# A change to a kernel

A Trainium2 kernel in raw Bass. Each change is traced through the code before it is run; then its result is given, and at the end why.

## The inputs

From the reference program:

~~~python
D_MODEL = 2048
BATCH = 1
SEQ = 1024
DEPTH = 2
CHUNK = 64
WINDOW = 128
WINDOW_CHUNKS = WINDOW // CHUNK
HEAD_DIM = 64
N_Q_HEADS = 16
N_KV_HEADS = 2
Q_PER_KV = N_Q_HEADS // N_KV_HEADS
D_ATTN = N_Q_HEADS * HEAD_DIM
D_KV = N_KV_HEADS * HEAD_DIM
D_RNN = 1024
N_RNN_BLOCKS = 16
RNN_BLOCK = D_RNN // N_RNN_BLOCKS
D_MIX = D_ATTN + D_RNN
D_IN = D_ATTN + 2 * D_KV + D_ATTN + D_RNN + D_RNN
CONV_WIDTH = 4
LRU_C = 8.0
ROPE_THETA = 10000.0
EPS = 1e-6
NEG_INF = -1e30
kernel_name = "hymba_swa_sink_rglru_hybrid"
_drawn_inputs = setup_inputs
def setup_inputs(seed: int = 0) -> dict:
    key = jax.random.key(seed)
    ks = jax.random.split(key, 16)
    f32 = jnp.float32
    x = jax.random.normal(ks[0], (BATCH, SEQ, D_MODEL), f32)
    norm_gain = 1.0 + 0.01 * jax.random.normal(ks[1], (DEPTH, D_MODEL), f32)
    w_in = jax.random.normal(ks[2], (DEPTH, D_MODEL, D_IN), f32) * D_MODEL ** -0.5
    conv_w = jax.random.normal(ks[3], (DEPTH, CONV_WIDTH, D_RNN), f32) * CONV_WIDTH ** -0.5
    conv_b = 0.01 * jax.random.normal(ks[4], (DEPTH, D_RNN), f32)
    w_rgate = jax.random.normal(ks[5], (DEPTH, N_RNN_BLOCKS, RNN_BLOCK, RNN_BLOCK), f32) * RNN_BLOCK ** -0.5
    b_rgate = 0.01 * jax.random.normal(ks[6], (DEPTH, D_RNN), f32)
    w_igate = jax.random.normal(ks[7], (DEPTH, N_RNN_BLOCKS, RNN_BLOCK, RNN_BLOCK), f32) * RNN_BLOCK ** -0.5
    b_igate = 0.01 * jax.random.normal(ks[8], (DEPTH, D_RNN), f32)
    a_c = jax.random.uniform(ks[9], (DEPTH, D_RNN), f32, minval=0.9, maxval=0.999)
    a0 = a_c ** (1.0 / LRU_C)
    lru_param = jnp.log(a0) - jnp.log1p(-a0)
    sinks = jax.random.normal(ks[10], (DEPTH, N_Q_HEADS), f32)
    w_out = jax.random.normal(ks[11], (DEPTH, D_MIX, D_MODEL), f32) * D_MIX ** -0.5
    final_gain = 1.0 + 0.01 * jax.random.normal(ks[12], (D_MODEL,), f32)
    return {"x": x, "norm_gain": norm_gain, "w_in": w_in, "conv_w": conv_w, "conv_b": conv_b,
            "w_rgate": w_rgate, "b_rgate": b_rgate, "w_igate": w_igate, "b_igate": b_igate,
            "lru_param": lru_param, "sinks": sinks, "w_out": w_out, "final_gain": final_gain}
def setup_inputs(seed=0):
    import zlib
    import numpy as np
    out = dict(_drawn_inputs(seed))
    spreads = {}
    factors = {'norm_gain': 8.0,
     'b_rgate': 8.0,
     'b_igate': 8.0,
     'sinks': 8.0,
     'final_gain': 33.621,
     'conv_b': 3.488}
    for name, (base, spread) in spreads.items():
        noise = np.random.default_rng([zlib.crc32(name.encode()), seed]).standard_normal(out[name].shape)
        drawn = base * np.exp(spread * noise) if base else spread * noise
        out[name] = __import__('jax').numpy.asarray(drawn.astype(out[name].dtype))
    for name, factor in factors.items():
        out[name] = (out[name] * factor).astype(out[name].dtype)
    return out
~~~

## The kernel

This version passes the check below. Parts that the changes do not touch are left out, as marked.

~~~python
from contextlib import ExitStack
import numpy as np
import concourse.bass as bass
from concourse import mybir
F32 = mybir.dt.float32
F32R = mybir.dt.float32r
ALU = mybir.AluOpType
ACT = mybir.ActivationFunctionType
AX_X = mybir.AxisListType.X
P = 128
DEPTH = 2
D = 2048
SEQ = 1024
TOK = 512
HALVES = SEQ // TOK
HD = 64
CH = 64
NCH = TOK // CH
KT = D // P
AT = 8
RT = 8
NKV = 2
TPK = AT // NKV
CW = 4
GW = 256
KU = 2
UPG = KT // KU
PG = 17
OG = 8
SLOTS = (PG + OG) * UPG
RING = 6
AHEAD = 3
X_FIRST = 4
HT = TOK // 2
FIN = [(2 * i + m, c) for i in range(KT // 8) for c in range(HT // P) for m in range(2)]
NF = len(FIN)
STORES_A = ((0, 4), (4, 8), (8, 12), (12, 16))
STORES_F = ((0, 2), (2, 4), (4, 6), (6, 7), (7, 8))
STORES_W = ((0, 4), (4, 8), (8, 12), (12, 16))
NS = 14
LAST = HALVES - 1
SQ_AT = [0, 0, 1, 2, 2, 3, 4, 4, 5, 6, 6, 7, 8, 8, 9, 10]
XH_AT = [0, 0, 0, 0, 1, 1, 3, 3, 4, 5, 6, 7, 8, 8, 9, 10]
SETUP_AT = 20
GRING = 2
EPS = 1e-6
NEG = -1e30
O0 = PG * UPG
TILES = 2 * (PG + OG)
GROUPS = [("kv", 0), *(("q", g) for g in range(4)), ("xr", 0), ("ga", 0), ("xr", 1), ("gr", 0), ("ga", 1),
          ("xr", 2), ("gr", 1), ("xr", 3), ("ga", 2), ("ga", 3), ("gr", 2), ("gr", 3),
          *(("o", g) for g in range(OG))]
STREAM = [(g, j) for j in range(5) for g in range(2)] + [(g, j) for g in range(2) for j in range(5, UPG)]
# ... lines 54 to 61 stand in the diff
JS = {"in": (0, 1, 4, 5), "out": (0, 1, 2, 3)}
LEAD = ((0, 0, 0, None), (1, 0, 1, 1), (3, 1, 1, 0), (2, 1, 0, 2))
LATE_OF = ((4, 0, 0, None), (5, 0, 1, None), (6, 1, 0, 3))
A11, S2, S3, S1, A12, S4, A22, A21 = range(8)
WHOLE = {A11: 0, A12: 1, A21: 2, A22: 3}
SUMS = {S1: 0, S3: 1, S2: 2, S4: 3}
def zone_of(g):
    return "in" if g < PG else "out"
BUILT = [sorted({g for h in range(HALVES) for g in SEVEN[h, l]}) for l in range(DEPTH)]
BLOCKS = (0, 2, 1, 3)
def beats_of(h, l, g):
    mine, ahead = g in SEVEN[h, l], g + 1 in SEVEN[h, l]
    blocks = g in BUILT[l] and zone_of(g) == "in"
    p = [("plain", g, j) for j in range(UPG) if not (mine or blocks) or j not in JS[zone_of(g)]]
    a = [("lead", g + 1, b) for b in range(4)]
    t = [("late", g, b) for b in range(3)]
    if blocks and not mine:
        p = [("block", g, b) for b in BLOCKS] + p
    if mine and ahead:
        return [t[:2], p[:1], p[1:2], p[2:3], a[:2], a[2:], t[2:], p[3:]]
    if mine:
        return [t[:1], t[1:2], p[:1], t[2:], p[1:2], [], p[2:3], p[3:]]
    if ahead:
        return [p[:1], p[1:2], p[2:3], p[3:4], [p[4], a[0]], [p[5], a[1]], a[2:], p[6:]]
    return [[n] for n in p]
def key_of(l, kind, g, j):
    what = {"lead": LEAD, "late": LATE_OF}[kind][j][0] if kind in ("lead", "late") else None
    if kind == "plain":
        return ("plain", l, g, j)
    if kind == "block":
        return ("block", l, g, j)
    return ("block", l, g, WHOLE[what]) if what in WHOLE else ("sum", l, g, SUMS[what])
UNIT, BEAT, CUM = [], {}, {}
for at in ((h, l, s) for h in range(HALVES) for l in range(DEPTH) for s in range(SLOTS)):
    h, l, s = at
    new = [("plain", *STREAM[s])] if s < 2 * UPG else beats_of(h, l, s // UPG)[s % UPG]
    BEAT[at] = list(range(len(UNIT), len(UNIT) + len(new)))
    UNIT += [(h, l, *n) for n in new]
    CUM[at] = len(UNIT)
TOTAL = len(UNIT)
FIRST_PLAIN, TOUCHED = {}, {}
for n, (h, l, kind, g, j) in enumerate(UNIT):
    if kind == "plain":
        FIRST_PLAIN.setdefault((h, l, g), n)
    TOUCHED.setdefault((h, l, g), n)
def sums_at(h, l, g):
    return UPG * (g - 1) + (6 if g - 1 in SEVEN[h, l] else 7)
def half_sum_at(h, l, g):
    return UPG * (g - 1) + (5 if g - 1 in SEVEN[h, l] else 6)
def tiles_read(kind, g, j):
    if kind == "plain":
        return {KU * j, KU * j + 1}
    if kind == "block":
        return {KU * i + j % 2 for i in JS[zone_of(g)]}
    if (kind, j) == ("lead", 0):
        return {KU * i for i in JS[zone_of(g)]}
    return {KU * i + 1 for i in JS[zone_of(g)]} if kind == "late" and j < 2 else set()
def after(test):
    return 1 + max(n for n, unit in enumerate(UNIT) if test(*unit))
READ = {(h, l, zone, k): after(lambda *u: u[:2] == (h, l) and zone_of(u[3]) == zone and k in tiles_read(*u[2:]))
        for h in range(HALVES) for l in range(DEPTH) for zone in JS for k in range(KT)}
OWN = {(h, l, g): after(lambda *u: u[:2] == (h, l) and u[3] == g and u[2] != "lead")
       for h in range(HALVES) for l in range(DEPTH) for g in range(PG + OG)}
LED = [(h, l, g) for h in range(HALVES) for l in range(DEPTH) for g in SEVEN[h, l]]
LED_AT = [[after(lambda *u: u == (h, l, "lead", g, b)) for h, l, g in LED] for b in range(4)]
ZONES = [(h, l, zone) for h in range(HALVES) for l in range(DEPTH) for zone in JS
         if any(zone_of(g) == zone for g in SEVEN[h, l])]
TURNED = {at: after(lambda *u: u[:2] == at[:2] and zone_of(u[3]) == at[2] and u[2] != "plain") for at in ZONES}
BATCH = [(l, g, 1 + (g + 1 in BUILT[l])) for l in range(DEPTH) for g in BUILT[l]
         if (g - max([0] + [n + 1 for n in range(g) if n not in BUILT[l]])) % 2 == 0]
BATCH.sort(key=lambda batch: batch[1] < PG)
# ... lines 133 to 139 stand in the diff
STORED = sorted(CUT_AT.values())
SPLIT = [n for n in range(TOTAL + UPG - RING) if n not in READY]
SPLIT_NO = {n: i + 1 for i, n in enumerate(SPLIT)}
X_BACK = [(h, l) for h in range(HALVES) for l in range(DEPTH) if l == 0 or (h, l, "in") in ZONES]
def stores_through(n):
    return sum(m % RING == n % RING for m in STORED if m <= n)
def tile_of(what, t):
    return 2 * GROUPS.index((what, t // 2)) + t % 2
def slot_of(what, t):
    return STREAM.index((GROUPS.index((what, t // 2)), UPG - 1)) + 1
SS = (12, 2)
# ... lines 151 to 157 stand in the diff
VAL = [v + 14 for v in VISIT[:NP]]
SB = 32
KB = (CH + TOK) // SB
WB = P // SB
V_AT = (20, VISIT[NP // 2 - 1] + 2)
XR_EV = [[slot_of("xr", j) + (6, 2)[h] * (j % 2) for j in range(RT)] for h in range(HALVES)]
R0 = [slot_of("xr", j) + 8 * (j % 2) for j in range(RT)]
MS = 129
TAB_LD = 70
T_AT = {(h, l, "out"): (126, 128, 136, 143) for h in range(HALVES) for l in range(DEPTH)}
T_AT.update({(1, 0, "in"): (25, 33, 41, 49), (1, 1, "in"): (6, 7, 9, 11)})
T_ORDER = {(h, l, "out"): (0, 1, 2, 3) for h in range(HALVES) for l in range(DEPTH)}
T_ORDER.update({(h, l, "in"): ((2, 0, 3, 1), (0, 1, 2, 3))[l] for h in range(HALVES) for l in range(DEPTH)})
T_ROOM = (1, 3, 0, 2)
HI_PART = {"in": (0, 0, 0, 1), "out": (0, 0, 0, 0)}
SPILL = (1, 3, 0, 2)
# ... lines 174 to 180 stand in the diff
GATES = [(what, 2 * g + m) for what, g in GROUPS if what in ("ga", "gr") for m in range(2)]
G0 = [slot_of(*gate) + 2 * (gate[1] % 2) for gate in GATES]
G1 = [max(G0[n] + 2, R0[t] + 14 if what == "gr" else VISIT[NP // 2 * (t // TPK + 1) + 1] + 4 + t % 2)
      for n, (what, t) in enumerate(GATES)]
G1_ORDER = sorted(range(len(GATES)), key=lambda n: (G1[n], n))
EV_K, EV_V = 0, 1
C_GAIN, C_SINK, C_CW, C_CB, C_BR, C_BI, C_LAM, NPAR = 0, 16, 24, 56, 64, 72, 80, 88
def build(nc, xt, w, blocks, gates, par, fgain, cossin, ident, out):
    with ExitStack() as ctx:
        def sb(name, shape, dt=F32):
            return ctx.enter_context(nc.sbuf_tensor(name, [P, *shape], dt))
        def over(name, at, shape, dt=F32R):
            return nc.alloc_sbuf_tensor_at(name, [P, *shape], dt, offset=at)
        def sem(name):
            return ctx.enter_context(nc.semaphore(name))
        operand = sb("operand", [KT, 2, TOK], F32R)
        x = sb("x", [KT, TOK])
        x_end = nc.sbuf_base
        mixed = sb("mixed", [KT, TOK])
        mixed_end = nc.sbuf_base
        q = sb("q", [NKV, TOK // SB, TPK, SB])
        q_end = nc.sbuf_base
        wcut = sb("wcut", [RING, 2, KU * GW], F32R)
        wall = over("wall", nc.sbuf_base - 4 * RING * 2 * KU * GW, [RING, 2, KU * GW], F32)
        kboth = sb("kboth", [NKV, CH + TOK])
        vfeat = sb("vfeat", [CH + TOK])
        vturn = sb("vturn", [CH + TOK])
        tab = sb("tab", [2, TOK])
        xcut = sb("xcut", [2, TOK], F32R)
        rstd = sb("rstd", [TOK])
        gy = sb("gy", [2, TOK])
        gt = sb("gt", [TOK])
        prob = sb("prob", [2, 2, 2, P])
        probT = sb("probT", [2, 2, 2, P])
        xr = sb("xr", [CW - 1 + TOK])
        xc = sb("xc", [TOK])
        sqr = sb("sqr", [2, TOK])
        mu = sb("mu", [TOK])
        acc = sb("acc", [TOK])
        gw = sb("gw", [GRING, 2, P])
        gwcut = sb("gwcut", [2, 2, P], F32R)
        khist = sb("khist", [DEPTH, CH])
        vhist = sb("vhist", [DEPTH, CH])
        chist = sb("chist", [DEPTH, RT, CW - 1])
        hlast = sb("hlast", [DEPTH, RT])
        pars = sb("pars", [DEPTH, NPAR])
        fg = sb("fg", [KT])
        lead_u = sb("lead_u", [HT])
        lead_v = sb("lead_v", [HT])
# ... lines 230 to 275 left out
        unit_done = sem("unit_done")
# ... lines 277 to 290 left out
        shift_done = sem("shift_done")
# ... lines 292 to 314 left out
        q_done = sem("q_done")
# ... lines 316 to 353 left out
        block = ctx.enter_context(nc.Block())
# ... lines 355 to 365 left out
        def at_t(h, l, zone, n):
            return NPAIR * ZONES.index((h, l, zone)) + n + 1
        def source(n):
            h, l, kind, g, j = UNIT[n]
            if kind == "plain":
                return w[l, g, j]
            if kind == "block":
                return blocks[j, l, g].rearrange("r (q c) -> (r q) c", c=TOK)
            what = (LEAD if kind == "lead" else LATE_OF)[j][0]
            if what in WHOLE:
                return blocks[WHOLE[what], l, g].rearrange("r (q c) -> (r q) c", c=TOK)
# ... lines 377 to 381 left out
        def per_layer(h, l, count, n):
            return h * (DEPTH * count) + (l * count + n)
# ... lines 384 to 393 left out
        @block.sync
        def _(sp_):
# ... lines 396 to 401 left out
            def w_load(n):
                at = n if n < TOTAL else n - UPG
                h, l, kind, g, j = UNIT[at]
                what = {"lead": LEAD, "late": LATE_OF}[kind][j][0] if kind in ("lead", "late") else None
                if what in SUMS:
                    sp_.wait_ge(built[what], 32 * (batch_of(l, g) + 1))
                if n in READY:
                    from_n = CUT_AT[key_of(l, kind, g, j)]
                    sp_.wait_ge(cut_out[from_n % RING], 16 * stores_through(from_n))
                    sp_.dma_start(wcut[:, n % RING, :, :].rearrange("p a c -> p (a c)").bitcast(F32),
                                  cuts[KEYS.index(key_of(l, kind, g, j))]).then_inc(w_in[n % RING], 16)
# ... lines 413 to 427 left out
            for h in range(HALVES):
                for l in range(DEPTH):
                    for s in range(SLOTS):
                        for u in BEAT[h, l, s]:
# ... lines 432 to 436 left out
                            if u + 2 in STORED:
                                sp_.wait_ge(w_lo, SPLIT_NO[u + 2])
                                sp_.dma_start(cuts[KEYS.index(key_of(l, *UNIT[u + 2][2:]))],
                                              wcut[:, (u + 2) % RING, :, :].rearrange("p a c -> p (a c)").bitcast(F32)
                                              ).then_inc(cut_out[(u + 2) % RING], 16)
                        if l == 0 and s in (4, TAB_LD):
                            sp_.wait_ge(q_done, per_layer(h, s // TAB_LD, AT, 1))
# ... lines 444 to 468 left out
                        if s + 8 in R0:
                            j = R0.index(s + 8)
# ... lines 471 to 481 left out
                        if l == 1 and s == O0 + (OG - 1) * UPG + 4 and h < LAST:
# ... lines 483 to 485 left out
            for n in range(TOTAL, TOTAL + UPG - RING):
# ... lines 487 to 500 left out
        @block.gpsimd
        def _(pool):
# ... lines 503 to 508 left out
            def copy(to, batch, what):
                l, g, size = BATCH[batch]
                src = (blocks[WHOLE[what], l, g:g + size] if what in WHOLE else sums[SUMS[what], l, g:g + size])
                pool.dma_start(sums[SUMS[to], l, g:g + size].rearrange("g r e -> (g r) e"),
                               src.rearrange("g r e -> (g r) e")).then_inc(built[to], 16)
            def add(to, batch, what):
                l, g, size = BATCH[batch]
                pool.dma_start(sums[SUMS[to], l, g:g + size].rearrange("g r e -> (g r) e"),
                               blocks[WHOLE[what], l, g:g + size].rearrange("g r e -> (g r) e"),
                               accum_op=ALU.add, max_dma_last_dim=4 * 4 * TOK).then_inc(built[to], 16)
            pool.wait_ge(unit_done, START_SUMS)
            for n in range(len(BATCH) + 1):
# ... lines 521 to 523 left out
                if n in OPENS:
                    pool.wait_ge(built[S4], 32 * n - 16)
                    add(S4, n - 1, A12)
                    pool.wait_ge(unit_done, at_unit(*OPENS[n]))
                if now:
                    copy(S1, n, A21)
# ... lines 530 to 533 left out
                    add(S3, n, A21)
                if before and n not in OPENS:
# ... lines 536 to 546 left out
        @block.tensor
        def _(pe):
# ... lines 549 to 553 left out
            def next_bank(n):
                h, l, kind, g, j = UNIT[n]
                if n > 0 and UNIT[n - 1][:2] == (h, l) and j == 0 and n == TOUCHED[h, l, g] and (kind == "lead" or (kind in ("plain", "block")
                                                                                     and g not in SEVEN[h, l])):
                    pe.wait_ge(evac, h * (DEPTH * TILES) + (l * TILES + 2 * g + 2))
            def unit(n):
                h, l, kind, g, j = UNIT[n]
                if n == BEAT[h, l, 0][0]:
                    pe.wait_ge(evac, h * (DEPTH * TILES) + (l * TILES + 2))
                if g in SEVEN[h, l] and kind == "late" and j == 0:
                    pe.wait_ge(lead_done, 3 * LED.index((h, l, g)) + 1)
                if g in SEVEN[h, l] and kind == "plain" and n == FIRST_PLAIN[h, l, g]:
                    pe.wait_ge(lead_back, LED.index((h, l, g)) + 1)
# ... lines 567 to 570 left out
                if kind in ("plain", "block"):
# ... lines 572 to 575 left out
            def whole(n):
                h, l, kind, g, j = UNIT[n]
                if kind == "plain":
                    parts = [(KU * j + kk, m, kk * GW + m * P) for kk in range(KU) for m in range(2)]
                else:
                    parts = [(KU * pair + j % 2, j // 2, P * i) for i, pair in enumerate(JS[zone_of(g)])]
# ... lines 582 to 592 left out
            def halved(n):
                h, l, kind, g, j = UNIT[n]
                zone = zone_of(g)
                what, m, half, t = (LEAD if kind == "lead" else LATE_OF)[j]
                if t is not None and g == next(i for i in SEVEN[h, l] if zone_of(i) == zone):
                    pe.wait_ge(xsum_lo, at_t(h, l, zone, NPAIR - 1))
                for i, pair in enumerate(JS[zone]):
                    for p, (a, b) in enumerate(((0, 0), (0, 1), (1, 0))):
                        if t is None:
                            src = operand[:, KU * pair + (kind == "late"), b, HT * half:HT * half + HT]
# ... lines 603 to 606 left out
                        last = pe.matmul(bank_of(l, 2 * g + m)[:, HT * half:HT * half + HT],
                                         wcut[:, n % RING, a, P * i:P * i + P], src,
                                         start=(kind == "lead" and j % 2 == 0 and (i, p) == (0, 0)),
                                         stop=(kind == "lead" and (i, p) == (NPAIR - 1, 2)), skip_group_check=True)
                return last
            def half_unit(i, half, tiles=(0, 1)):
                j = (i + (UPG - RING) * half) % UPG
                slot = (TOTAL + j - (UPG if half == 0 or j >= UPG - RING else 0)) % RING
                if (half == 0 or i >= RING) and 0 in tiles:
                    pe.wait_ge(w_lo, SPLIT_NO[TOTAL + i - (RING if half else UPG)])
                elif i == 0:
                    pe.wait_ge(evac, at_evac(LAST, DEPTH - 1, TILES - 3))
                for kk in range(KU):
                    k = KU * j + kk
                    for m in tiles:
                        c = kk * GW + m * P
                        for n, (a, b) in enumerate(((0, 0), (0, 1), (1, 0))):
                            last = pe.matmul(last_bank(half, m)[:, 0:HT], wcut[:, slot, a, c:c + P],
                                             operand[:, k, b, HT * half:HT * half + HT],
                                             start=(i == 0 and kk == 0 and n == 0),
                                             stop=(i == UPG - 1 and kk == KU - 1 and n == 2))
                if half == 0 or i < RING or i == UPG - 1:
# ... lines 629 to 661 left out
            def scores(h, l, p):
# ... lines 663 to 666 left out
                if 2 * p % NCH == 0:
                    pe.wait_ge(q_done, per_layer(h, l, AT, TPK * (kv + 1)) + 1)
# ... lines 669 to 719 left out
            for h in range(HALVES):
                for l in range(DEPTH):
                    for s in range(SLOTS):
                        if h == LAST and l == DEPTH - 1 and s >= SLOTS - UPG:
                            half_unit(s - (SLOTS - UPG), 0)
# ... lines 725 to 733 left out
                        if s in VAL:
                            values(h, l, VAL.index(s))
                        if s in VISIT[:NP]:
                            scores(h, l, VISIT.index(s))
# ... lines 738 to 740 left out
            for i in range(UPG - 2):
# ... lines 742 to 744 left out
            for m in range(2):
                for i in range(UPG - 2, UPG):
# ... lines 747 to 780 left out
        @block.scalar
        def _(act):
# ... lines 783 to 787 left out
            def xsum_cut_hi(h, l, zone, n):
                i = T_ORDER[h, l, zone][n]
                act.wait_ge(xsum_done, at_t(h, l, zone, n))
                if zone == "out" and i >= 2:
                    act.wait_ge(op_lo, at_op(h, l, 1, AT + RT // 2 * (i - 1) - 1))
                act.activation(xsum[zone][i][:, HI_PART[zone][i], :, :], xraw[zone][i][:, :, :],
                               ACT.Copy).then_inc(xsum_hi, 1)
            def lead_copy_out(h, l, g):
                n = LED.index((h, l, g))
# ... lines 797 to 800 left out
            def lead_copy_back(h, l, g):
                n = LED.index((h, l, g))
# ... lines 803 to 814 left out
            def mixed_hi(h, l, k):
                n = GATES.index(("ga", k) if k < AT else ("gr", k - AT))
                act.wait_ge(mixed_done, per_layer(h, l, KT, G1_ORDER.index(n) + 1))
# ... lines 818 to 853 left out
            def shift(h, l, n, tile):
# ... lines 855 to 857 left out
                if n > 1:
                    act.wait_ge(q_done, per_layer(h, l, AT, n - 1) + 1)
                for quad in range(4):
                    src, dst = 32 * quad, 32 * (quad ^ 1)
                    act.activation(gy[dst:dst + 32, 1, :], bank_of(l, tile)[src:src + 32, :],
                                   ACT.Copy).then_inc(shift_done, 1)
# ... lines 864 to 969 left out
            for h in range(HALVES):
                for l in range(DEPTH):
                    for s in range(SLOTS):
# ... lines 973 to 979 left out
                        for zone in JS:
                            if (h, l, zone) in ZONES:
                                for n in range(NPAIR):
                                    if s - 1 == T_AT[h, l, zone][n]:
                                        xsum_cut_hi(h, l, zone, n)
                        for p in range(NP):
                            if s == VAL[p] + 1:
                                attn_out(h, l, p)
                        for j in range(RT):
                            if s in (R0[j] + 6, R0[j] + 8):
                                gate_out(h, l, j, (s - R0[j] - 6) // 2)
                        if h == 0 and l == 0 and s == R0[0]:
                            act.wait_ge(dve_set, 4)
                        if h > 0 and l == 0 and s == 0:
                            for k in (KT - 2, KT - 1):
                                square(h - 1, DEPTH, k)
                            for k in (KT - 2, KT - 1):
                                gain(h - 1, k)
                        if h > 0 and l == 0 and s == SS_OUT - 1:
                            squares_hi(h - 1, DEPTH)
                        if h > 0 and l == 0 and s == SS_OUT + 1:
                            root(h - 1, DEPTH)
                        for k in range(X_EARLY if h else X_FIRST, KT):
                            if l == 0 and s == XH_AT[k]:
                                x_hi(h, 0, k)
                        for k in range(X_EARLY if h else 0, KT):
                            if l == 0 and s == SQ_AT[k]:
                                square(h, 0, k)
                        if l == 1 and s == 0:
                            for k in (KT - 2, KT - 1):
                                square(h, 1, k)
                        for k in range(X_EARLY, KT):
                            if l == 1 and s == (k - X_EARLY) // 2:
                                x_hi(h, 1, k)
                        if h == 0 and l == 0 and s == SS[0]:
                            act.wait_ge(par_in, 16)
                            act.activation(eps[:, 1:2], eps[:, 0:1], ACT.Sqrt)
                        if h == 0 and l == 0 and s == SS[l] - 1:
                            act.wait_ge(pool_set, 3)
                            act.activation(ones_r[:, :], ones[:, :], ACT.Copy)
                        if s == SS[l] - 1:
                            squares_hi(h, l)
                        if s == SS[l] + 1:
                            root(h, l)
                        if h == 0 and l == 0 and s == SETUP_AT - 1:
                            decay_setup()
                        if s == KV_EV:
                            raw_value(h, l)
                            shift(h, l, 0, EV_K)
# ... lines 1029 to 1036 stand in the diff
                                spread_values(h, l, kv, s - V_AT[kv])
                        if s - 3 in R0:
                            conv_hi(h, l, R0.index(s - 3))
                        if s - 1 in G0:
                            gate_tanh(h, l, G0.index(s - 1))
                        for p in range(NP):
                            for i in range(2):
                                if s == VISIT[p] + 4 + i:
                                    exponent(h, l, p, i)
                        for j in range(RT):
                            if s == R0[j] + 2:
                                gate_weights_hi(h, l, j)
                            if s == R0[j] + 10:
                                rnn_a(h, l, j)
                        for k in range(KT):
                            if s == (MS + k // 2 if k < KT - 2 else MS + 10 + 2 * (k % 2)):
                                mixed_hi(h, l, k)
                            if s == XS + k // 2 and k < X_EARLY and (l == 0 or h < LAST):
                                x_hi(h, l + 1, k)
                            if l == 1 and h < LAST and k < X_EARLY and s == XQ + 2 * k:
                                early_square(h, k)
                        for j in range(RT):
                            if s == R0[j] + 12:
                                rnn_mult(h, l, j)
                        for g in range(OG - 1):
                            late = LATE if g == OG - 2 and l == DEPTH - 1 and h == LAST else 0
                            if s == O0 + UPG * (g + 1) + late:
                                for k in (2 * g, 2 * g + 1):
                                    square(h, l + 1, k)
                                for k in (2 * g, 2 * g + 1):
                                    if l == 1:
                                        gain(h, k)
                        for g in SEVEN[h, l]:
                            if s == sums_at(h, l, g):
                                lead_copy_back(h, l, g)
                        for u in BEAT[h, l, s][1:]:
                            if u + AHEAD < TOTAL and u + AHEAD not in READY:
                                weight_hi(u + AHEAD)
                                act.wait_ge(w_hi, SPLIT_NO[u + AHEAD])
            act.activation(eps[:, 1:2], eps[:, 0:1], ACT.Sqrt)
            def last_square(half, k):
                act.wait_ge(fin_res, 2 * half + k % 2 + 1)
                if half == 0:
                    act.wait_ge(acc_done, at_acc(LAST, DEPTH * KT + k - 1))
                part = slice(HT * half, HT * half + HT)
                act.activation(sqr[:, k % 2, part], x[:, k, part], ACT.Square).then_inc(fin_sq, 1)
            for k in (KT - 2, KT - 1):
                last_square(0, k)
            weight_hi(TOTAL)
# ... lines 1086 to 1088 left out
            for i in range(1, UPG - RING):
# ... lines 1090 to 1099 left out
        @block.vector
        def _(dve):
# ... lines 1102 to 1119 left out
            def operand_sums(h, l, zone, n):
# ... lines 1121 to 1146 left out
                dve.wait_ge(mixed_done, per_layer(h, l, KT, max(G1_ORDER.index(GATES.index(("ga", k)))
# ... lines 1148 to 1150 left out
                if i >= 2:
                    dve.wait_ge(op_lo, at_op(h, l, 1, AT + RT // 2 * (i - 1) - 1))
# ... lines 1153 to 1162 left out
            def lead_half_sum(h, l, g):
                n = LED.index((h, l, g))
                dve.wait_ge(lead_copy, n + 1)
                dve.tensor_tensor(lead_u[:, :], lead_u[:, :], bank_of(l, 2 * g)[:, HT:TOK], ALU.subtract).then_inc(lead_half, 1)
            def lead_sums(h, l, g):
                n = LED.index((h, l, g))
# ... lines 1169 to 1173 left out
                dve.tensor_tensor(first[:, HT:TOK], second[:, HT:TOK], lead_u[:, :], ALU.add).then_inc(lead_done, 1)
                dve.tensor_tensor(lead_v[:, :], second[:, 0:HT], lead_u[:, :], ALU.subtract).then_inc(lead_done, 1)
                dve.wait_ge(lead_done, 3 * n + 2)
                dve.tensor_tensor(second[:, HT:TOK], lead_v[:, :], second[:, HT:TOK], ALU.subtract).then_inc(lead_done, 1)
            def x_lo(h, l, k):
                dve.wait_ge(op_hi, at_op(h, l, 0, k))
                src, gain = (x if l == 1 else mixed), l % DEPTH
                dve.scalar_tensor_tensor(operand[:, k, 1, :], src[:, k, :], pars[:, gain, C_GAIN + k:C_GAIN + k + 1],
                                         operand[:, k, 0, :].bitcast(F32), ALU.mult, ALU.subtract).then_inc(op_lo, 1)
            def mixed_lo(h, l, k):
                dve.wait_ge(op_hi, at_op(h, l, 1, k))
                dve.tensor_tensor(operand[:, k, 1, :], mixed[:, k, :], operand[:, k, 0, :].bitcast(F32),
                                  ALU.subtract).then_inc(op_lo, 1)
            def add_square(h, n, k):
                i = n * KT + k
                dve.wait_ge(sq_done, at_sq(h, i + 1))
                if h > 0 and n == 0 and k == X_EARLY:
                    dve.wait_ge(early_acc, h * (X_EARLY - 1))
                    dve.wait_ge(ss_done, 3 * h)
                    ins = dve.tensor_tensor(acc[:, :], gt[:, :], sqr[:, k % 2, :], ALU.add)
                elif k == 0:
                    if h or n:
                        dve.wait_ge(ss_done, h * 3 + n)
                    ins = dve.tensor_copy(acc[:, :], sqr[:, 0, :])
                else:
                    dve.wait_ge(acc_done, at_acc(h, i))
                    ins = dve.tensor_tensor(acc[:, :], acc[:, :], sqr[:, k % 2, :], ALU.add)
                ins.then_inc(acc_done, 1)
            def squares_lo(h, n):
                dve.wait_ge(ss_hi, 3 * h + n + 1)
                dve.tensor_tensor(xcut[:, 1, :], acc[:, :], xcut[:, 0, :].bitcast(F32), ALU.subtract).then_inc(ss_lo, 1)
            def add_early_square(h, k):
                dve.wait_ge(early_sq, h * X_EARLY + (k + 1))
                if k > 1:
                    dve.wait_ge(early_acc, h * (X_EARLY - 1) + (k - 1))
                dve.tensor_tensor(gt[:, :], gt[:, :], gy[:, k % 2, :], ALU.add).then_inc(early_acc, 1)
            def reciprocal_root(h, n):
                dve.wait_ge(root_done, h * 3 + n + 1)
                if n == DEPTH:
                    dve.reciprocal(rout[:, :], rout[:, :]).then_inc(rout_done, 1)
                else:
                    dve.reciprocal(rstd[:, :], rstd[:, :]).then_inc(rstd_done, 1)
                    dve.wait_ge(rstd_done, h * DEPTH + n + 1)
            def scale_out(h, k):
                dve.wait_ge(rout_done, h + 1)
                dve.wait_ge(gained, h * KT + k + 1)
                dve.tensor_tensor(x[:, k, :], x[:, k, :], rout[:, :], ALU.mult).then_inc(scaled, 1)
            def tables(h, l):
                dve.wait_ge(tab_in, per_layer(h, l, 32, 32))
                dve.tensor_tensor(tab[:, 0, :], tab[:, 0, :], rstd[:, :], ALU.mult)
                mark(dve.tensor_tensor(tab[:, 1, :], tab[:, 1, :], rstd[:, :], ALU.mult))
            def rope(h, l, n, tile):
                dve.tensor_tensor(gy[:, 0, :], bank_of(l, tile)[:, :], tab[:, 0, :], ALU.mult)
                dve.wait_ge(shift_done, per_layer(h, l, 4 * (AT + 1), 4 * n + 4))
                dve.tensor_tensor(gy[:, 1, :], gy[:, 1, :], tab[:, 1, :], ALU.mult).then_inc(evac, 1)
                dve.wait_ge(evac, at_evac(h, l, tile))
            def group_done(h, l, tile):
                dve.wait_ge(unit_done, OWN[h, l, tile // 2])
            def keys(h, l):
                dve.wait_ge(evac, at_evac(h, l, EV_K))
                mark(dve.tensor_tensor(gy[:, 0, :], gy[:, 0, :], tab[:, 0, :], ALU.mult))
                mark(dve.tensor_tensor(gy[:, 1, :], gy[:, 1, :], tab[:, 1, :], ALU.mult))
                dve.wait_ge(s_done, per_layer(h, l, NP, 1))
                for kv in range(NKV):
                    a = HD * kv
                    dve.tensor_copy(kboth[a:a + HD, kv, 0:CH], khist[a:a + HD, l, :]).then_inc(k_done, 1)
                    dve.tensor_tensor(kboth[a:a + HD, kv, CH:CH + TOK], gy[a:a + HD, 0, :],
                                      gy[a:a + HD, 1, :], ALU.add).then_inc(k_done, 1)
            def vals(h, l):
                dve.wait_ge(evac, at_evac(h, l, EV_V))
                dve.tensor_copy(vfeat[:, 0:CH], vhist[:, l, :]).then_inc(k_done, 1)
                dve.tensor_tensor(vfeat[:, CH:CH + TOK], vfeat[:, CH:CH + TOK], rstd[:, :],
                                  ALU.mult).then_inc(k_done, 1)
            def keep_last_chunk(h, l):
                dve.wait_ge(k_done, per_layer(h, l, 6, 6))
                dve.wait_ge(cross_done, per_layer(h, l, 2, 2))
                for kv in range(NKV):
                    a = HD * kv
                    dve.tensor_copy(khist[a:a + HD, l, :], kboth[a:a + HD, kv, TOK:TOK + CH])
                dve.tensor_copy(vhist[:, l, :], vfeat[:, TOK:TOK + CH])
            def turn_values(h, l):
                dve.wait_ge(k_done, per_layer(h, l, 6, 6))
                if h or l:
                    dve.wait_ge(vkey_act, (h * DEPTH + l) * 2 * WB)
                dve.transpose(vturn[:, :], vfeat[:, :]).then_inc(vturn_done, 1)
            def spread_values(h, l, kv, a):
                if (kv, a) == (0, 0):
                    dve.wait_ge(vturn_done, h * DEPTH + l + 1)
                    if l == 0:
                        dve.wait_ge(sq_done, at_sq(h, KT))
                if (kv, a) == (1, 0):
                    dve.wait_ge(s_done, per_layer(h, l, NP, NP // 2) + 1)
                src = HD * kv + SB
                dve.tensor_scalar(vkey[kv][SB * a:SB * a + SB, :, SB:HD],
                                  vturn[src:src + SB, :].rearrange("p (n d) -> p n d", n=KB),
                                  0.5, None, ALU.mult).then_inc(vkey_dve, 1)
            def query(h, l, t):
                group_done(h, l, tile_of("q", t))
                rope(h, l, t + 1, tile_of("q", t))
                dve.tensor_tensor(q[:, t // TPK, :, t % TPK, :], gy[:, 0, :].rearrange("p (b c) -> p b c", c=SB),
                                  gy[:, 1, :].rearrange("p (b c) -> p b c", c=SB), ALU.add).then_inc(q_done, 1)
            def gate_in(h, l, n):
                tile = tile_of(*GATES[n])
                group_done(h, l, tile)
                dve.tensor_tensor(gate_buf(n), bank_of(l, tile)[:, :], rstd[:, :], ALU.mult).then_inc(evac, 1)
# ... lines 1279 to 1282 left out
            def gated(h, l, n):
# ... lines 1284 to 1289 left out
                k = t if what == "ga" else AT + t
# ... lines 1291 to 1356 left out
            def lru_scan(h, l, j):
# ... lines 1358 to 1361 left out
                dve.tensor_tensor_scan(mixed[:, AT + j, :], acc[:, :], i_in[j % 2], hlast[:, l, j:j + 1],
                                       ALU.mult, ALU.add).then_inc(scan_done, 1)
                dve.wait_ge(scan_done, per_layer(h, l, RT, j + 1))
                dve.tensor_copy(hlast[:, l, j:j + 1], mixed[:, AT + j, TOK - 1:TOK])
            def residual(h, l, t):
                if t % 2 == 0 and (h, l) in X_BACK:
                    dve.wait_ge(xres_in[t // 2], 16 * X_BACK.index((h, l)) + 16)
                group_done(h, l, tile_of("o", t))
                dve.tensor_tensor(x[:, t, :], bank_of(l, tile_of("o", t))[:, :], x[:, t, :], ALU.add).then_inc(evac, 1)
            def decay_table():
# ... lines 1372 to 1384 left out
                sinks = pars[:, :, C_SINK:C_SINK + AT]
# ... lines 1386 to 1400 left out
            for h in range(HALVES):
                for l in range(DEPTH):
                    for s in range(SLOTS):
# ... lines 1404 to 1409 left out
                        for g in range(OG - 1):
                            late = LATE if g == OG - 2 and l == DEPTH - 1 and h == LAST else 0
                            if s == O0 + UPG * (g + 1) + late:
# ... lines 1413 to 1440 left out
                            if s == R0[j] + 9:
                                lru_z(h, l, j)
                                lru_input(h, l, j)
                        if s - 1 in R0:
                            taps(h, l, R0.index(s - 1), 0)
                        if s - 2 in R0:
                            taps(h, l, R0.index(s - 2), 1)
                        if s - 4 in R0:
                            conv_lo(h, l, R0.index(s - 4))
                        if s - 3 in R0:
                            gate_weights_lo(h, l, R0.index(s - 3))
                        for k in range(X_EARLY if h else X_FIRST, KT):
                            if l == 0 and s == XH_AT[k]:
                                x_lo(h, 0, k)
                        if h > 0 and l == 0 and s == 1:
                            for k in (KT - 2, KT - 1):
                                add_square(h - 1, DEPTH, k)
                        if h > 0 and l == 0 and s == SS_OUT - 1:
                            squares_lo(h - 1, DEPTH)
                        if h > 0 and l == 0 and s == SS_OUT + 1:
                            reciprocal_root(h - 1, DEPTH)
                        for k in range(X_EARLY if h else 0, KT):
                            if l == 0 and s == SQ_AT[k]:
                                add_square(h, 0, k)
                        if h == 0 and l == 0 and s == SETUP_AT:
                            decay_table()
                        for k in range(KT):
                            if h > 0 and l == 0 and s == NS + 2 * k:
                                scale_out(h - 1, k)
                        if l == 1 and s == 0:
                            for t in (KT - 2, KT - 1):
                                add_square(h, 1, t)
                        for k in range(X_EARLY, KT):
                            if l == 1 and s == (k - X_EARLY) // 2:
                                x_lo(h, 1, k)
                        if s == SS[l] - 1:
                            squares_lo(h, l)
                        if s == SS[l] + 1:
                            reciprocal_root(h, l)
                            tables(h, l)
                        if s == KV_EV + 1:
                            vals(h, l)
                            keys(h, l)
                        if s == KV_EV + 3:
                            keep_last_chunk(h, l)
                        if s == VT_TR:
                            turn_values(h, l)
                        for kv in range(NKV):
# ... lines 1489 to 1495 stand in the diff
                                softmax_max(h, l, p)
                        if s in G0:
                            gate_in(h, l, G0.index(s))
                        if s - 2 in G0:
                            silu(h, l, G0.index(s - 2))
                        for n in range(len(GATES)):
                            if s == G1[n]:
                                gated(h, l, n)
                        for j in range(RT):
                            if s == R0[j] + 13:
                                lru_scan(h, l, j)
                        if s in XR_EV[h]:
                            conv(h, l, XR_EV[h].index(s))
                        for k in range(KT):
                            if s == (MS + k // 2 if k < KT - 2 else MS + 10 + 2 * (k % 2)):
                                mixed_lo(h, l, k)
                            if s == XS + k // 2 and k < X_EARLY and (l == 0 or h < LAST):
                                x_lo(h, l + 1, k)
                            if l == 1 and h < LAST and 0 < k < X_EARLY and s == XQ + 2 * k:
                                add_early_square(h, k)
                        for g in range(OG - 1):
                            late = LATE if g == OG - 2 and l == DEPTH - 1 and h == LAST else 0
                            if s == O0 + UPG * (g + 1) + 1 + late:
                                add_square(h, l + 1, 2 * g)
                                add_square(h, l + 1, 2 * g + 1)
                        for u in BEAT[h, l, s][1:]:
                            if u + AHEAD < TOTAL and u + AHEAD not in READY:
                                weight_lo(u + AHEAD)
                                dve.wait_ge(w_lo, SPLIT_NO[u + AHEAD])
            def last_residual(half, t):
                dve.wait_ge(unit_done, TOTAL + half * (RING + 1 + t % 2))
                part = slice(HT * half, HT * half + HT)
                dve.tensor_tensor(x[:, t, part], last_bank(half, t % 2)[:, 0:HT], x[:, t, part],
                                  ALU.add).then_inc(fin_res, 1)
            def half_scale(i):
                dve.wait_ge(gained, LAST * KT + 2 * i + 2)
                to = rout[:, 0:HT].unsqueeze(1).to_broadcast([P, 2, HT])
                dve.tensor_tensor(scaled_a[:, 2 * i:2 * i + 2, :], x[:, 2 * i:2 * i + 2, 0:HT], to,
                                  ALU.mult).then_inc(half_out, 2)
            for t in (KT - 2, KT - 1):
                last_residual(0, t)
            dve.wait_ge(acc_done, at_acc(LAST, KT * (DEPTH + 1) - 2))
            for k in (KT - 2, KT - 1):
                dve.wait_ge(fin_sq, k % 2 + 1)
                dve.tensor_tensor(acc[:, 0:HT], acc[:, 0:HT], sqr[:, k % 2, 0:HT], ALU.add).then_inc(fin_acc, 1)
                dve.wait_ge(fin_acc, k % 2 + 1)
            weight_lo(TOTAL)
            dve.wait_ge(half_root, 1)
# ... lines 1544 to 1567 left out
def rope_tables():
# ... lines 1569 to 1573 left out
    both = np.stack([cos, sin]).astype(np.float32)
    return np.ascontiguousarray(both.reshape(2, P, HALVES, TOK).transpose(0, 2, 1, 3))
def kernel(x, norm_gain, w_in, conv_w, conv_b, w_rgate, b_rgate, w_igate, b_igate,
# ... lines 1577 to 1584 left out
    xt = arr(x)[0].T.reshape(KT, P, HALVES, TOK).transpose(2, 1, 0, 3)
    wi = arr(w_in).reshape(DEPTH, UPG, KU, P, PG, GW).transpose(0, 4, 1, 3, 2, 5)
    wo = arr(w_out).reshape(DEPTH, UPG, KU, P, OG, GW).transpose(0, 4, 1, 3, 2, 5)
    start = {"q": 0, "kv": 4, "ga": 5, "xr": 9, "gr": 13, "o": PG}
    w = np.concatenate([wi, wo], axis=1)[:, [start[what] + n for what, n in GROUPS]]
    pairs = np.stack([w[:, g, JS[zone_of(g)]] for g in range(PG + OG)], axis=1)
    blocks = pairs.reshape(DEPTH, PG + OG, NPAIR, P, KU, 2, P).transpose(5, 4, 0, 1, 3, 2, 6)
    blocks = blocks.reshape(4, DEPTH, PG + OG, P // 4, 4 * TOK)
    w = w.reshape(DEPTH, PG + OG, UPG, P, KU * GW)
# ... lines 1594 to 1598 left out
    sink = np.repeat(np.repeat(sink[..., None], 2, axis=4).reshape(TPK, DEPTH, AT), SB, axis=0)
# ... lines 1600 to 1607 left out
    args = [nc.dram_tensor(f"in_{k}", a.shape, mybir.dt.from_np(a.dtype), kind="ExternalInput").ap()
            for k, a in arrays.items()]
    out = nc.dram_tensor("out_0", (HALVES, P, KT, TOK), F32, kind="ExternalOutput").ap()
# ... lines 1611 to 1617 left out
~~~

## The check

Each version is built for the chip and then run in the instruction-level simulator with its race detector on. The run must end, and the outputs must be finite and agree with the reference within bounds. A version can fail by a data race, a semaphore race, a deadlock, NaN or inf, wrong values, a read of memory that it has not written, or a refusal by the build. The simulator fills memory that was never written with NaN and refuses most reads of bytes that still belong to an earlier tile.

## Change 1, to the kernel above

~~~diff
--- before.py
+++ after.py
@@ -54,8 +54,9 @@
 STREAM += [(g, j) for g in range(2, PG + OG) for j in range(UPG)]
 X_EARLY = 8
 WARM = 9
-IN_LAST = 15
-IN_SEVEN = {(0, 0): (), (0, 1): (), (1, 0): range(7, IN_LAST + 1), (1, 1): range(7, IN_LAST + 1)}
+IN_LAST = 16
+MADE = ((5, 6), (2, 3))
+IN_SEVEN = {(0, 0): (), (0, 1): (), (1, 0): range(7, IN_LAST + 1), (1, 1): range(4, IN_LAST + 1)}
 SEVEN = {(h, l): (*IN_SEVEN[h, l], *range(PG + 2, PG + (7 if (h, l) == (LAST, DEPTH - 1) else 8)))
          for h in range(HALVES) for l in range(DEPTH)}
 NPAIR = 4
@@ -133,7 +134,7 @@
 KEYS = []
 CUT_AT = {}
 for n, (h, l, kind, g, j) in enumerate(UNIT):
-    if h == 0 and zone_of(g) == "in" and g in BUILT[l] and (kind, j) != ("block", WHOLE[A21]):
+    if h == 0 and (g in MADE[l] or zone_of(g) == "in" and g in BUILT[l]) and (kind, j) != ("block", WHOLE[A21]):
         CUT_AT[key_of(l, kind, g, j)] = n
         KEYS.append(key_of(l, kind, g, j))
 READY = {n for n, (h, l, *unit) in enumerate(UNIT) if h > 0 and key_of(l, *unit) in CUT_AT}
@@ -151,7 +152,7 @@
 SS_OUT = 3
 KV_EV = 13
 VT_TR = 18
-Q_AT = [2 * UPG + 4 * t for t in range(AT)]
+Q_AT = [[2 * UPG + UPG * (t // 2) + (4, 2)[h] * (t % 2) for t in range(AT)] for h in range(HALVES)]
 NB = NCH * NKV
 NP = NB // 2
 VISIT = [36 + UPG * p for p in range(NP + 2)]
@@ -174,7 +175,7 @@
 SPILL_AT = 1
 RELOAD = UPG * IN_LAST + 7
 START_SUMS = 8
-OPENS = {3: (0, 0, 132), 9: (0, 1, 132)}
+OPENS = {3: (0, 0, 132), 9: (0, 1, 132), 15: (1, 0, 0)}
 XQ = 166
 LATE = 5
 XS = O0 + (OG - 1) * UPG + 1
@@ -1029,8 +1030,8 @@
                             raw_key(h, l)
                         if s == KV_EV + 2:
                             key_cross(h, l)
-                        if s in Q_AT:
-                            t = Q_AT.index(s)
+                        if s in Q_AT[h]:
+                            t = Q_AT[h].index(s)
                             shift(h, l, t + 1, tile_of("q", t))
                         for kv in range(NKV):
                             if s - V_AT[kv] in range(WB):
@@ -1489,7 +1490,7 @@
                             if s - V_AT[kv] in range(WB):
                                 spread_values(h, l, kv, s - V_AT[kv])
                         for t in range(AT):
-                            if s == Q_AT[t] + 1:
+                            if s == Q_AT[h][t] + 1:
                                 query(h, l, t)
                         for p in range(NP):
                             if s == VISIT[p] + 2:
~~~

### Trace

1. The hunks in order.
   - `IN_LAST` goes 15 to 16. `IN_SEVEN` becomes 7..16 for (1,0) and 4..16 for (1,1). `MADE` names groups 5,6 of layer 0 and 2,3 of layer 1. Touched: the unit list, `BUILT`, `BATCH`, `LED`, `READ`, `OWN`, `TURNED`, `SPLIT`.
   - The `CUT_AT` condition also admits `MADE` groups. Touched: DRAM `cuts`, `cut_out`, `READY`.
   - `Q_AT` becomes a list per half. Touched: `shift_done`, `q_done`, `evac`, `gy`, `q`.
   - `OPENS` gains `15: (1, 0, 0)`. Touched: `built`, `sums`.
   - Both users of `Q_AT` index it by `h`. `RELOAD` moves from 127 to 135 by its formula.

2. Beats. In (1,1) group 3 is only `ahead`: eight plains, giving p0@24, p1@25, p2@26, p3@27, p4+a0@28, p5+a1@29, a2+a3@30, p6+p7@31. Group 4 is mine and ahead: t0+t1@32, p0@33, p1@34, p2@35, a0+a1@36, a2+a3@37, t2@38, p3@39. Group 16 is mine and not ahead: t0@128, t1@129, p0@130, t2@131, p1@132, nothing@133, p2@134, p3@135. Each list has eight entries. An empty beat existed before in group 15, and the printed weight-split loops of ScalarE and VectorE take `BEAT[...][1:]`, which is safe when empty.

3. PSUM banks and `evac`. `next_bank` at the lead of g waits for 2g+2 within the layer. The offset and `bank_of` are left out. A non-lead group g starts at slot 8g just as group g-1 finishes, so the count fits four rotating banks: g-2 must be evacuated. Does the lead of group 4 at slot 28 find group 2 evacuated? `Q_AT[1]` = 16, 18, 24, 26, 32, 34, 40, 42, and `query` runs one slot later. Group 2 drains at 25 and 27, before 28. Group 5 leads at 36, and group 3 drains at 33 and 35. Group 6 leads at 44, and q6, q7 drain at 41 and 43. Group 7 leads at 52, and `XR_EV[1]` gives 48, 50. Group 16 leads at 124, and ga3 drains at 120 and 122. The old odd offset of 4 would have drained q3 at 29; the new offset of 2 removes that.

4. Order of `evac` increments. They must come in tile order, since waits use `at_evac(h, l, tile)`. For h=1: 17, 19, 25, 27, 33, 35, 41, 43, then 48, 50, 56, 58. Monotone. For h=0 `Q_AT[0]` is 16, 20, ..., 44, exactly the old list.

5. `shift` and `gy`. Can the earlier odd shift overwrite `gy[:, 1]` still being read? `act.wait_ge(q_done, per_layer(h, l, AT, n - 1) + 1)` holds it. With n=t+1 it asks for t+1; since `query` t raises its own increment afterwards, the counter must start one up, as `scores` asking TPK*(kv+1)+1 also shows. `rope` then waits 4n+4 on `shift_done`. Scores p=0 at slot 36 want q tiles 0..3, ready at 27. This closes on those waits.

6. Lead handshakes of the new groups. Group 4: `half_sum_at` = 8·3+6 = 30 and `sums_at` = 31. Late unit 0 at 32 waits on `lead_done`, and the first plain at 33 on `lead_back`, both from slot 31. Group 5: 37 and 38, late at 40, first plain at 41. Group 16: 125 and 126, late at 128, first plain at 130. The x sums of (1,1) are made at 6, 7, 9, 11, and `xsum_lo` is waited on before the first use at slot 29.

7. Operand reuse. `mixed_hi` starts at `MS` = 129, while group 16 now reads tiles in another order. Its wait line is left out, but `READ` is computed for this purpose. In h=0 group 16 is blocks 0,2,1,3 at 128..131, then plains 2,3,6,7 at 132..135.
   - Tile 1 is last read at 131 and is wanted at ScalarE slot 129.
   - Tiles 4,5 are read at 132 and wanted at 131.
   - Tiles 6,7 are read at 133 and wanted at 132.
   - Tiles 12,13 are read at 134 and wanted at 135.

   Does that close a cycle? PE's unit at 131 needs its weight split, made `AHEAD` = 3 units earlier, in slot 128. Units 132 and 133 are split in slots 129 and 130, before the blocked slots 131 and 132. The last `VAL` is 106 and the last RNN gate work is near 124, so no printed PE work at 129..133 needs a later ScalarE or VectorE slot. The slack is about one unit, but there is no cycle. Stores agree: the sync queue's store of unit 133 at slot 131 needs the split of slot 130.

8. The same for h=1. Tile 1 is last read at 129 (late t1), tiles 4,5 at 130, 6,7 at 132, 12,13 at 134, 14,15 at 135. The hi/lo slots are 129, 131, 132, 135, 139/141. Blocking at 129 waits on late t1, a sum unit split `AHEAD` = 3 units earlier, and at 132 on a plain unit whose weights come READY from `cuts`. Late t2 (A22) is a stored block too. No cycle.

9. x-sum memory and reload. `X_BACK` ties the "in" sums to the x region; the allocation is left out. Their last reader is late t2 of group 16 at slot 131. `RELOAD` = 8·16+7 = 135, after it, as 127 followed 123. The first residual uses group 17 near slot 144 and waits on `xres_in`. The "out" sums with i≥2 wait on `op_lo` of mixed tiles; i<2 start at slot 126 while "in" sums are live. Where these lie is in lines not printed; two 8 KiB sums would fit `q` exactly, whose readers have finished. Nothing printed puts them in x.

10. Stored cuts. Groups 5,6 of layer 0 have eight plains in both halves, as do 2,3 of layer 1, so every READY key exists. Sums keys are not in `CUT_AT` and are loaded from `sums`. A21 is excluded and never used as a lead or late operand. `key_of(l, *UNIT[u + 2][2:])` takes u's layer; a stored unit within two of a layer start would be wrong, but those are groups 0,1, never stored. KEYS = (70+16)+(91+16) = 193, or 96.5 MiB of DRAM at 512 KiB each; its declaration is left out. Reads wait on `cut_out` by `stores_through`, recomputed from `STORED`.

11. Pool batches. Out-zone: 0..2 (layer 0) and 3..5 (layer 1). In-zone layer 0: 7,9,11,13,15, batches 6..10. Layer 1: 4,6,8,10,12,14,16, batches 11..17, the last of size 1 since 17 is not built. At n=15 the queue waits for `built[S4]` ≥ 464 = 32·14+16, the copy of batch 14, then adds and waits for unit (1,0,0). Reaching that unit needs only batches 0..5, the last three opened at (0,0,132). Batches 9..14 follow (0,1,132), and group 4's batch 11 is due at (1,1,28). Batches 15..17 are due from about (1,1,92). No cycle. The body of `at_unit` is left out; slot 0 is a key of `CUM`.

12. No fault follows from the printed lines. The riskiest new access is the overwrite of operand tile 1 at slot 129 of the first half while block 3 reads it at 131; the unit-based `READ` count orders it, and the split `AHEAD` of 3 keeps it from deadlocking. Next are the unseen body of `at_unit` and the larger DRAM buffer. The matching retimings of `Q_AT`, `RELOAD` and `OPENS` fit the new unit order, so the forecast is a pass.

Verdict before the run: it passes the check (chance of passing: 80 in 100).

### Result

The version failed with a data race.

~~~text
PsumBankConflict: PSUM bank conflict (core 0): DVE READ(proj0) and the earlier Activation READ(proj0) both use PSUM bank 0, partitions 0-31, and nothing orders them: the earlier instruction is Activation instruction #1234 and engine DVE is only synchronized with Activation instructions through #1233.
Prior Instruction I-21065 : ACT Activation wait:S[q_done]>=23 out=[dt.float32@gy_set+33280:[[1024, 32], [1, 512]]] in=[dt.float32@proj0_set:[[512, 32], [1, 512]], 0, 1, 0] func=ActivationFunctionType.Copy  update:S[shift_done]++1
Current Instruction I-26635 : DVE TensorTensor wait:S[unit_done]>=476 out=[dt.float32@gy_set:[[1024, 128], [1, 512]]] in=[dt.float32@proj0_set:[[512, 128], [1, 512]], dt.float32@tab_set:[[1024, 128], [1, 512]]] op=AluOpType.mult 
~~~

## Trying a fix

`DVE READ(proj0)` is the first multiply of `rope`; its `unit_done` 476 is 400+36+40, the end of group 4 in (1,0). The ScalarE read waits for `q_done` 23 = 16+7: `shift` with n=7, query tile 6, quadrant 0. So both engines read one tile's bank, and `rope` waits for `shift_done` only after its multiply. Earlier, shift at slot s was followed by that slot's `w_hi`, on which `weight_lo` likely waits before slot s+1. The widened `CUT_AT` makes group 5 READY, so slots 37 to 44 split nothing; tile 6 shifts at 40 and is queried at 41. Groups 2 and 3 likewise expose tiles 0 to 3 in (1,1). A repair must order the bank read after all four copies; moving the wait inside `rope` covers every query and keeps the stored cuts.

~~~diff
--- before.py
+++ after.py
@@ -1225,6 +1225,6 @@
                 mark(dve.tensor_tensor(tab[:, 1, :], tab[:, 1, :], rstd[:, :], ALU.mult))
             def rope(h, l, n, tile):
+                dve.wait_ge(shift_done, per_layer(h, l, 4 * (AT + 1), 4 * n + 4))
                 dve.tensor_tensor(gy[:, 0, :], bank_of(l, tile)[:, :], tab[:, 0, :], ALU.mult)
-                dve.wait_ge(shift_done, per_layer(h, l, 4 * (AT + 1), 4 * n + 4))
                 dve.tensor_tensor(gy[:, 1, :], gy[:, 1, :], tab[:, 1, :], ALU.mult).then_inc(evac, 1)
                 dve.wait_ge(evac, at_evac(h, l, tile))
~~~

The count 4n+4 covers all four quadrant copies of the same tile, so VectorE reads the bank only after ScalarE has finished with it. `shift` waits only for the previous query, so the earlier wait adds no cycle and no counter changes. The remaining risk is another VectorE access that leaned on the vanished weight splits, for example in slots 13 to 28 of (1,1) or 37 to 54 of (1,0), perhaps in lines left out. The printed handshakes there look explicit, which favours a pass. Chance of passing: 77 in 100.

The patched version passed the check.

The pass confirms that waiting for all four copies before the first bank read closes the reported conflict in the simulator; the patched version was not run on a chip.

The patch cures the fault. It gives up only the overlap of the copies with the first multiply, and keeps every hunk of the change.

"followed by that slot's `w_hi`" guesses at left-out lines and does not fit: after `shift`, slot 40 splits only `BEAT[h, l, s][1:]`, which is empty. "`shift` waits only for the previous query" overlooks `if n > 1:` and left-out lines. Groups 4 to 6 of (1,1) lost splits too, beyond "slots 13 to 28".

## Why change 1 failed

The rule is in the message and in the Trainium skill's PSUM page: two engines on one bank and quadrant collide, even read against read, with error 1004 and mostly wrong data. A chip would be harmed if the reads overlap; not run.

Before the change the protection was incidental: likely VectorE's split at slot 41, placed before `query`, waiting for a ScalarE split issued after the `shift` of slot 40.

The trace in hindsight. Step 5 failed. It asked only whether `gy[:, 1]` could be overwritten, then closed on "`rope` then waits 4n+4 on `shift_done`". It assumed that this wait covered all of `rope`, though in the printed lines it stood below the first multiply. The patched version moves it above.

Step 3 tested banks only for PE against evacuation, never ScalarE's read against VectorE's.

Step 10 checked that every READY key exists and is stored, but not the waits lost with each skipped split. `if u + AHEAD < TOTAL and u + AHEAD not in READY:` guards both engines' weight work in the printed loops. Those loops cover only `BEAT[h, l, s][1:]`; that the left-out lines treat each slot's first unit the same way is inferred. The slot of `query` plus `AHEAD` = 3 lands in newly READY units for q tiles 6 and 7 of (1,0), and for tiles 0 to 4 and 6 of (1,1). The guard, the slots and the place of the wait were visible before the run.

Step 12 therefore named the wrong riskiest access, and its "No fault follows from the printed lines" was false: nothing printed orders the first multiply of `rope` after the copies of `shift`. The recounts of 193 keys, 464 for `built[S4]` and the `Q_AT[1]` slots hold.

To carry over. When a change lets work be skipped, here weight splits for units newly in `READY`, list the cross-engine waits that went with it, and recheck each pair of PSUM accesses, reads or writes, by two different engines to one bank and quadrant, placing each wait against the first such access and not the last.
